# A change to a kernel

A Trainium2 kernel in raw Bass. Each change is traced through the code before it is run; then its result is given, and at the end why.

## The inputs

From the reference program:

~~~python
D_MODEL = 1024
BATCH = 1
SEQ = 512
DEPTH = 2
DA_HEADS = 8
DA_HEAD_DIM = 64
DA_WIDTH = DA_HEADS * 2 * DA_HEAD_DIM
SSD_WIDTH = D_MODEL
SSD_HEAD_DIM = 64
SSD_HEADS = SSD_WIDTH // SSD_HEAD_DIM
SSD_GROUPS = 2
SSD_STATE = 128
SSD_CONV = 4
SSD_CHUNK = 128
SSD_CONV_DIM = SSD_WIDTH + 2 * SSD_GROUPS * SSD_STATE
SW_HEADS = 16
SW_KV_HEADS = 2
SW_GQ = SW_HEADS // SW_KV_HEADS
SW_HEAD_DIM = 64
SW_WIDTH = SW_HEADS * SW_HEAD_DIM
SW_KV_WIDTH = SW_KV_HEADS * SW_HEAD_DIM
WINDOW = 128
Q_BLOCK = 128
EPS = 1e-5
N_EVEN = (DEPTH + 1) // 2
N_ODD = DEPTH // 2
EVEN_IN = 4 * DA_WIDTH + SSD_WIDTH + SSD_CONV_DIM + SSD_HEADS
EVEN_SPLITS = [DA_WIDTH, 2 * DA_WIDTH, 3 * DA_WIDTH, 4 * DA_WIDTH,
               4 * DA_WIDTH + SSD_WIDTH, 4 * DA_WIDTH + SSD_WIDTH + SSD_CONV_DIM]
ODD_IN = 2 * SW_WIDTH + 2 * SW_KV_WIDTH
ODD_SPLITS = [SW_WIDTH, SW_WIDTH + SW_KV_WIDTH, SW_WIDTH + 2 * SW_KV_WIDTH]
DEPTH_2 = 1
HEAD_DIM = 64
SB_HEADS = 4
DSA_HEADS = 4
NSA_HEADS = 4
def setup_inputs(seed=0):
    out = dict(first_inputs(seed))
    for name, value in second_inputs(seed + 1).items():
        if name != "x":
            out[name + "_2"] = value
    return out
def setup_inputs(seed=0):
    import zlib
    import numpy as np
    out = dict(_drawn_inputs(seed))
    spreads = {}
    factors = {'conv_b_a': 2.788,
     'ssd_norm_a': 3.955,
     'lambda_q1_a': 8.0,
     'lambda_k1_a': 8.0,
     'lambda_k2_a': 2.8,
     'subln_a': 6.812,
     'norm_c': 7.126,
     'b_in_c': 4.336,
     'cmp_pos_k_2': 8.0,
     'cmp_pos_v_2': 3.475,
     'norm_mem_q_2': 8.0,
     'norm_mem_kv_2': 6.816,
     'sinks_c': 4.913,
     'norm_ffn_2': 8.0}
    for name, (base, spread) in spreads.items():
        noise = np.random.default_rng([zlib.crc32(name.encode()), seed]).standard_normal(out[name].shape)
        drawn = base * np.exp(spread * noise) if base else spread * noise
        out[name] = __import__('jax').numpy.asarray(drawn.astype(out[name].dtype))
    for name, factor in factors.items():
        out[name] = (out[name] * factor).astype(out[name].dtype)
    return out
~~~

## The kernel

This version passes the check below. Parts that the changes do not touch are left out, as marked.

~~~python
import math
from contextlib import ExitStack
import concourse.bass as bass
import numpy as np
from concourse import mybir
F32 = mybir.dt.float32
F32R = mybir.dt.float32r
ALU = mybir.AluOpType
ACT = mybir.ActivationFunctionType
AXX = mybir.AxisListType.X
P = 128
D = 1024
S = 512
NT = S // P
KD = D // P
# ... lines 16 to 20 left out
SW_H = 16
# ... lines 22 to 55 left out
START = {}
# ... lines 57 to 61 left out
def build(nc, w_dram, x_dram, mem_dram, const_dram, cols_dram, rows_dram, big_dram, out_dram):
    ctx = ExitStack()
    with ctx:
# ... lines 65 to 81 left out
        H_PLACE, HL_PLACE = take(KD * S), take(KD * S)
        h_hi = at("h_hi", [P, KD, S], F32R, H_PLACE)
        h_lo = at("h_lo", [P, KD, S], F32R, HL_PLACE)
# ... lines 85 to 93 left out
        ps = ctx.enter_context(nc.psum_tensor("ps", [P, 8, 512], F32))
# ... lines 95 to 97 left out
        def sem(name):
            stage_sems.append(nc.alloc_semaphore(name))
            return stage_sems[-1]
# ... lines 101 to 105 left out
        def const(name):
            a, w = CONSTS[name]
            return consts[:, a:a + w]
# ... lines 109 to 137 left out
        def stream(sp, n_cut):
            end = min(cut_before[0] + n_cut + RAW, N_UNITS)
            for u in range(issued[0], end):
                if u >= RAW:
                    sp.wait_ge(lo_ready, u - RAW + 1)
                sp.dma_start(raw[:, u % RAW, :], w_dram[u]).then_inc(raw_loaded[u % RAW], 16)
            issued[0] = max(issued[0], end)
# ... lines 145 to 150 left out
        def cut_low(eng, u):
            eng.wait_ge(hi_ready, u + 1)
            eng.tensor_tensor(cut_lo[:, u % CUT, :], raw[:, u % RAW, :], cut_hi[:, u % CUT, :].bitcast(F32),
                              ALU.subtract).then_inc(lo_ready, 1)
# ... lines 155 to 161 left out
        def run(*parts):
# ... lines 163 to 165 left out
                def _(sp):
                    for s in old_sems:
                        sp.sem_clear(s)
                    for p in parts:
                        p.sync(sp)
                    stream(sp, n_cut)
                    for p in parts:
                        p.store(sp)
                @block.tensor
                def _(pe):
                    for p in parts:
                        for _ in p.pe(pe) or ():
                            pass
                @block.scalar
                def _(act):
                    for p in parts:
                        for _ in p.act(act) or ():
                            pass
                @block.vector
                def _(dve):
                    for p in parts:
                        for _ in p.dve(dve) or ():
                            pass
                @block.gpsimd
                def _(pool):
                    for p in parts:
                        p.pool(pool)
            end_stage(n_cut)
        def end_stage(n_cut):
            cut_before[0] += n_cut
            first_unit[0] = cut_before[0] - 1
            for s in old_sems:
                nc.release_semaphore(s)
            old_sems.clear()
        class Part:
            cuts = 0
            def sync(self, sp):
                pass
            def store(self, sp):
                pass
            def pe(self, pe):
                pass
            def act(self, act):
                pass
            def dve(self, dve):
                pass
            def pool(self, pool):
                pass
# ... lines 214 to 222 left out
            def sync(self, sp):
                for t in range(NT):
                    sp.dma_start(x[:, t, :], x_dram[t * P:(t + 1) * P, :]).then_inc(x_tile[t], 16)
            def act(self, act):
                act.dma_start(consts[:, 0:P], const_dram[:, 0:P]).then_inc(const_loaded, 16)
                act.dma_start(cols[:, :], cols_dram).then_inc(small_loaded, 16)
                act.dma_start(rows[:, :], rows_dram.partition_broadcast(P)).then_inc(small_loaded, 16)
            def pe(self, pe):
                pe.wait_ge(const_loaded, 16)
            def dve(self, dve):
                dve.memset(neg_half, -0.5).then_inc(setup_chain, 1)
            def pool(self, pool):
                pool.wait_ge(setup_chain, 1)
        class Lambda(Part):
            def act(self, act):
                act.wait_ge(lam_dots, 2)
                act.activation(small[:, 334:336], small[:, 332:334], ACT.Exp).then_inc(lam_exps, 1)
                act.activation(small[:, 336:352], row("a_log"), ACT.Exp).then_inc(lam_exps, 1)
                act.wait_ge(tables_loaded, 16)
# ... lines 242 to 257 left out
        class Norm(Part):
# ... lines 259 to 265 left out
            def act(self, act):
# ... lines 267 to 276 left out
                for k in range(KD):
                    act.wait_ge(self.turned, k + 1)
                    act.activation(h_hi[:, k, 0:self.n_tok], ps[:, k, 0:self.n_tok], ACT.Copy,
                                   scale=col(self.gain, k)).then_inc(self.out_hi, 1)
# ... lines 281 to 298 left out
            def pool(self, pool):
                for t in range(self.nt):
                    pool.wait_ge(self.mean, t + 1)
                    pool.tensor_tensor(rs[:, t:t + 1], ms[:, t:t + 1], neg_half[:, 0:1], ALU.pow)\
                        .then_inc(self.rooted, 1)
            def pe(self, pe):
                for t in range(self.nt):
                    pe.wait_ge(self.scaled, t + 1)
                    for k in range(KD):
                        last = pe.transpose(ps[:, k, t * P:(t + 1) * P], self.xs[:, t, k * P:(k + 1) * P], ident)
                        if t == self.nt - 1:
                            last.then_inc(self.turned, 1)
        class Projection(Part):
            def __init__(self, tag, stage, jobs, outs, nt=NT, banks=(0, 1, 2, 3, 4, 5, 6, 7), norm=None, low="dve"):
                self.done, self.out_act, self.out_dve = sem(tag + "_done"), sem(tag + "_out_act"), sem(tag + "_out_dve")
# ... lines 314 to 329 left out
            def bank(self, i, n):
                return ps[:, self.banks[i % len(self.banks)], 0:n]
            def emptied(self, pe, i):
                j = i - len(self.banks)
                if j >= 0:
                    who = self.outs[j][0]
                    n = sum(o[0] == who for o in self.outs[:j + 1])
                    pe.wait_ge(self.out_act if who == "act" else self.out_dve, n)
# ... lines 338 to 375 left out
            def act(self, act):
                for f in range(self.n + 1):
                    if f < self.n:
                        cut_high(act, self.u0 + f + 1)
                    for i, (who, what, dst, arg) in enumerate(self.outs):
# ... lines 381 to 383 left out
                        bank = self.bank(i, self.widths[i])
                        if what == "copy":
# ... lines 386 to 393 stand in the diff
                    if self.low == "dve" and f < self.n:
                        cut_low(dve, self.u0 + f + 1)
                    for i, (who, what, dst, arg) in enumerate(self.outs):
# ... lines 397 to 399 left out
                        bank = self.bank(i, self.widths[i])
                        if what == "copy":
                            dve.tensor_scalar(dst, bank, arg, None, ALU.mult).then_inc(self.out_dve, 1)
# ... lines 403 to 416 left out
                        elif what == "add_row":
                            dve.tensor_tensor(dst, bank, arg, ALU.add).then_inc(self.out_dve, 1)
                    yield
            def pool(self, pool):
                if self.low == "pool":
                    for f in range(1, self.n + 1):
                        cut_low(pool, self.u0 + f)
        class Combine(Part):
            def __init__(self, tag, stage, y, nk, x_back=0, before=None):
                self.done, self.out_dve = sem(tag + "_done"), sem(tag + "_out_dve")
# ... lines 427 to 430 left out
            def act(self, act):
                for k in range(1, self.cuts + 1):
                    cut_high(act, self.u0 + k)
# ... lines 434 to 448 left out
            def dve(self, dve):
                for k in range(1, self.cuts + 1):
                    cut_low(dve, self.u0 + k)
                if self.x_back:
                    dve.wait_ge(x_loaded, self.x_back)
                for b in range(8):
                    t, half = b // 2, b % 2
                    xv = x[:, t, half * 512:(half + 1) * 512]
                    dve.wait_ge(self.done, b + 1)
                    dve.tensor_tensor(xv, ps[:, b, :], xv, ALU.add).then_inc(self.out_dve, 1)
        class Turn(Part):
            def __init__(self, tag, src, dst, nk, gain=None, gate=None):
                self.turned, self.silued, self.gated, self.out_hi, self.out_lo = (
                    sem(tag + n) for n in ("_turned", "_silued", "_gated", "_out_hi", "_out_lo"))
                self.src, self.dst, self.nk, self.gate, self.silus_issued = src, dst, nk, gate, False
                self.gain = gain or (lambda k: 1.0)
            def pe(self, pe):
                for k in range(self.nk):
                    for t in range(NT):
                        last = pe.transpose(ps[:, k, t * P:(t + 1) * P], self.src(t, k), ident)
                    last.then_inc(self.turned, 1)
            def silus(self, act):
                self.silus_issued = True
                for k in range(self.nk):
                    act.activation(self.gate(k), self.gate(k), ACT.Silu).then_inc(self.silued, 1)
            def act(self, act):
                if self.gate and not self.silus_issued:
                    self.silus(act)
                for k in range(self.nk):
                    if self.gate:
                        act.wait_ge(self.gated, k + 1)
                        act.activation(self.dst(k)[0], self.gate(k), ACT.Copy).then_inc(self.out_hi, 1)
# ... lines 481 to 484 left out
            def dve(self, dve):
                for k in range(self.nk):
# ... lines 487 to 491 left out
                    else:
                        dve.wait_ge(self.out_hi, k + 1)
                        dve.scalar_tensor_tensor(self.dst(k)[1], ps[:, k, :], self.gain(k),
                                                 self.dst(k)[0].bitcast(F32), ALU.mult, ALU.subtract)\
                           .then_inc(self.out_lo, 1)
            def pool(self, pool):
                for k in range(self.nk if self.gate else 0):
                    pool.wait_ge(self.out_hi, k + 1)
                    pool.tensor_tensor(self.dst(k)[1], self.gate(k), self.dst(k)[0].bitcast(F32),
# ... lines 501 to 507 stand in the diff
            NP = 4
            LAG = 3 if maps == 2 else 4
            NPT = LAG - 1
            fills = fill.n if fill else 0
            def first_turn(step):
                return min(step, n) * fill.pe_turns // n
            def turns(step):
# ... lines 515 to 523 left out
            scored, lifted, maxed, expd, mixed, turned, pT_out, valued, out_done, dve_chain, esunk, squared = (
                sem(tag + "_" + m) for m in names)
            def score(i, m):
# ... lines 527 to 530 left out
            def pT(i):
                a = (i % NPT) * 512
                return big_row[:, a:a + 512] if maps == 2 else scr[:, 2048 + a:2560 + a]
            def stat(first, i, m=None):
                a = first + (2 * (i % 4) if maps == 2 else i % 8)
                return small[:, a:a + maps] if m is None else small[:, a + m:a + m + 1]
            NMAX, DEN, RDEN, ESINK, RATIO = 300, 308, 316, 324, 354
# ... lines 538 to 551 stand in the diff
                            if i >= NS:
                                pe.wait_ge(lifted, i - NS + 1)
                            for m in range(maps):
# ... lines 555 to 561 stand in the diff
                            if i >= nb_t:
                                pe.wait_ge(pT_out, i - nb_t + 1)
# ... lines 564 to 567 left out
                        if step >= LAG:
# ... lines 569 to 577 left out
                    for _ in filler or ():
                        pass
# ... lines 580 to 588 stand in the diff
                            if "sink" in u:
                                act.activation(stat(ESINK, i), u["sink"], ACT.Exp, bias=stat(NMAX, i))\
                                   .then_inc(esunk, 1)
                            for m in range(maps):
# ... lines 593 to 603 left out
                        if squares and step >= LAG + 2:
# ... lines 605 to 608 left out
                            act.activation(junk[:, :], u["out"], ACT.Square, accum_out=squares(i))\
                               .then_inc(squared, 1)
                    for _ in filler or ():
                        pass
                @block.vector
# ... lines 614 to 619 stand in the diff
                        dve.wait_ge(dve_chain, links[0])
                    for step in range(n + LAG + 1):
                        if step > LAG:
                            i, u = step - LAG - 1, units[step - LAG - 1]
                            if maps == 1:
# ... lines 625 to 630 left out
                                    link(dve.tensor_tensor(stat(RDEN, i), stat(RDEN, i), u["gate"], ALU.mult))
# ... lines 632 to 638 left out
                        if step < n:
# ... lines 640 to 647 left out
                                    last = dve.scalar_tensor_tensor(prob(i, m), u["mask"], u["slope"], score(i, m),
                                                                    ALU.mult, ALU.add)
                            last.then_inc(lifted, 1)
                            dve.wait_ge(lifted, i + 1)
                            for m in range(maps):
# ... lines 653 to 655 left out
                                last = dve.tensor_tensor(stat(NMAX, i), stat(NMAX, i), u["neg_sink"], ALU.min)
                            last.then_inc(maxed, 1)
# ... lines 658 to 664 stand in the diff
                            link(dve.reciprocal(stat(RDEN, i), stat(DEN, i)))
                            link(dve.scalar_tensor_tensor(stat(RATIO, i, 0), stat(DEN, i, 0), neg_lam,
                                                          stat(RDEN, i, 1), ALU.mult, ALU.mult))
# ... lines 668 to 673 stand in the diff
            return ap[:, t * P:(t + 1) * P]
        Q, K, V, G, Z, XBC = 0, 4096, 8192, 12288, 16384, 20480
        qT, kT, gT = part(Q, [8, S]), part(K, [8, S]), part(G, [8, S])
        v_tok, z_tok = part(V, [NT, D]), part(Z, [NT, D])
        xbc = part(XBC, [12, S])
# ... lines 679 to 682 left out
        for tok, what in ((v_tok, "copy"), (z_tok, "silu")):
# ... lines 684 to 691 left out
        conv_chain = sem("conv_chain")
# ... lines 693 to 695 left out
        units = []
        for h in range(DA_H):
            for t in range(NT):
                w = (t + 1) * P
                units.append(dict(q=[token(qT[m * 64:m * 64 + 64, h, :], t) for m in range(2)],
                                  k=[kT[m * 64:m * 64 + 64, h, 0:w] for m in range(2)], w=w,
                                  mask=const("alibi")[:, S - w:S], slope=2.0 ** -(h + 1),
# ... lines 703 to 708 left out
        sl_mean, sl_rooted, sl_scaled, silu_done = (
            sem(m) for m in ("sl_mean", "sl_rooted", "sl_scaled", "silu_done"))
        dt_turned, dt_chain, dt_biased, dt_exp, dt_ln, dta_ready = (
            sem(m) for m in ("dt_turned", "dt_chain", "dt_biased", "dt_exp", "dt_ln", "dta_ready"))
        heads_a = y_a[:, :, :].rearrange("p t (g w) -> p (t g) w", w=P)
        class DtAndScale(Part):
            def pe(self, pe):
                for t in range(NT):
                    last = pe.transpose(ps[:, 7, t * 16:(t + 1) * 16], dt_T[0:16, t * P:(t + 1) * P],
                                        ident[0:16, 0:16])
                last.then_inc(dt_turned, 1)
            def act(self, act):
                nabs = small[:, 784:848]
                act.wait_ge(dt_biased, 1)
                act.activation(nabs, nabs, ACT.Exp).then_inc(dt_exp, 1)
                act.wait_ge(dt_exp, 1)
                act.activation(nabs, nabs, ACT.Ln, bias=1.0).then_inc(dt_ln, 1)
                for j in range(12):
                    act.activation(xbc[:, j, :], xbc[:, j, :], ACT.Silu).then_inc(silu_done, 1)
            def pool(self, pool):
                pool.wait_ge(sl_mean, 1)
                for t in range(NT):
                    pool.tensor_tensor(rs[:, t * 8:t * 8 + 8], ms[:, t * 8:t * 8 + 8], neg_half[:, 0:8], ALU.pow)\
                        .then_inc(sl_rooted, 1)
            def scale(self, eng, t):
# ... lines 734 to 737 left out
            def dve(self, dve):
                v, nabs, relu = small[:, 720:784], small[:, 784:848], small[:, 848:912]
                dve.tensor_scalar(ms[:, 0:32], ss[:, 0:32], 1.0 / P, EPS_A, ALU.mult, ALU.add).then_inc(sl_mean, 1)
                dve.wait_ge(dt_turned, 1)
                dve.tensor_tensor(v.rearrange("p (t h) -> p t h", t=NT),
                                  ps[:, 7, 0:64].rearrange("p (t h) -> p t h", t=NT),
                                  row("dt_bias").unsqueeze(1).broadcast_to([P, NT, 16]), ALU.add).then_inc(dt_chain, 1)
# ... lines 745 to 759 left out
            def pe(self, pe):
                pe.wait_ge(sl_scaled, NT)
                pe.wait_ge(xs_out_act, 5)
                pe.wait_ge(xs_out_dve, 5)
                pe.wait_ge(decays_ready, 1)
                pe.wait_ge(cb_masked, 2)
# ... lines 766 to 821 left out
            def act(self, act):
                for i in range(0, 10, 2):
                    act.wait_ge(turned_x, i + 1)
                    act.activation(xs_dst(i), ps[:, i % 5, :], ACT.Copy).then_inc(xs_out_act, 1)
                turn_a.silus(act)
                act.wait_ge(decay_sums, 1)
                act.activation(decays, ps[:, 5, 0:192], ACT.Exp).then_inc(decays_ready, 1)
# ... lines 829 to 842 left out
            def pool(self, pool):
                pool.wait_ge(dta_ready, 1)
                make_dstr(pool, 0)
                make_dstr(pool, 1)
                pool.wait_ge(xs_out_act, 4)
                pool.wait_ge(xs_out_dve, 4)
                times_dt(pool, NT - 1, xdt_pool)
# ... lines 850 to 982 left out
            def sync(self, sp):
                sp.wait_ge(y_done, 8)
                sp.dma_start(x[:, :, :], x_dram.rearrange("(t p) d -> p t d", p=P)).then_inc(x_loaded, 16)
                sp.dma_start(big_row[:, :], big_dram[0, :].partition_broadcast(P)).then_inc(big_loaded, 16)
            def pool(self, pool):
                pool.wait_ge(gs_mean, 1)
                pool.tensor_tensor(rs[:, 0:8], ms[:, 0:8], neg_half[:, 0:8], ALU.pow).then_inc(gs_rooted, 1)
            def dve(self, dve):
                dve.wait_ge(sd_squared, 8)
                dve.tensor_scalar(ms[:, 0:8], ss[:, 0:8], 1.0 / 512, EPS_A, ALU.mult, ALU.add).then_inc(gs_mean, 1)
                dve.wait_ge(gs_rooted, 1)
                for i in range(5):
                    dve.tensor_scalar(groups_b[:, i, :], groups_b[:, i, :], rs[:, i:i + 1], None, ALU.mult)\
                       .then_inc(gs_scaled, 1)
            def act(self, act):
                act.wait_ge(gs_rooted, 1)
                for i in range(5, 8):
                    act.activation(groups_b[:, i, :], groups_b[:, i, :], ACT.Copy, scale=rs[:, i:i + 1])\
                       .then_inc(gs_scaled_act, 1)
            def pe(self, pe):
                pe.wait_ge(gs_scaled, 5)
                pe.wait_ge(gs_scaled_act, 3)
                pe.wait_ge(y_out, 8)
                pe.wait_ge(st_out, 8)
# ... lines 1007 to 1020 left out
        fill_c = Projection("in_c2", "in_c2", [("F",)] * 8,
                            [("dve", "bias", gT[:, j, :], (col("bg", j), 1.0)) for j in range(8)],
                            banks=(6, 7), low="pool")
        units = []
        for h in range(SW_H):
            kv, hp = h // 8, (h % 2) * 64
            for t in range(NT):
                lo = max(t - 1, 0) * P
                w = (t + 1) * P - lo
                units.append(dict(q=[token(qT[hp:hp + 64, h // 2, :], t)], k=[kT[hp:hp + 64, kv, lo:lo + w]], w=w,
                                  mask=const("sw")[:, 2 * P - w:], slope=2.0 ** (-8.0 * (h + 1) / SW_H),
# ... lines 1032 to 1036 left out
        turn_c = Turn("oc", lambda t, k: o_tok[:, t, k * P:(k + 1) * P], lambda k: (h_hi[:, k, :], h_lo[:, k, :]), 8,
                      gate=lambda k: gT[:, k, :])
# ... lines 1039 to 1046 left out
            def act(self, act):
                for t in range(NT):
                    act.wait_ge(*self.x_ready(t))
                    act.activation(scr[:, t * D:(t + 1) * D], x[:, t, :], ACT.Square, accum_out=ss[:, 32 + t:33 + t])\
                       .then_inc(self.squared, 1)
            def pool(self, pool):
                for t in range(NT):
                    pool.wait_ge(self.mean, t + 1)
                    pool.tensor_tensor(rs[:, 32 + t:33 + t], ms[:, 32 + t:33 + t], neg_half[:, 0:1], ALU.pow)\
                        .then_inc(self.rooted, 1)
# ... lines 1057 to 1075 left out
        ft = part(0, [15, S])
        tv = part(7680, [NT, 512])
        gm = part(9728, [24, S])
        o_abc = part(22016, [NT, 768])
        jobs = [("F",)] * 15 + [("T", 512, 2)]
        outs = []
        for j in range(15):
            scale = 0.125 if j in (0, 1, 4, 5, 11, 12) else 1.0
# ... lines 1084 to 1086 left out
        swapped, sin_done, cos_done, rope_done, gates_done, widx_done = (
# ... lines 1088 to 1103 left out
        with nc.Block() as block:
            @block.sync
            def _(sp):
                stream(sp, fill_m2.n)
            @block.gpsimd
            def _(pool):
                for j in range(11):
                    hp = P if j < 10 else 64
# ... lines 1112 to 1119 left out
            def _(pe):
                filler = fill_m2.pe(pe)
# ... lines 1122 to 1137 left out
                for h in range(4):
# ... lines 1139 to 1147 left out
                    for b in range(NT):
                        bank = z_bank(3, b)
# ... lines 1150 to 1165 left out
            def _(act):
                filler = fill_m2.act(act)
                def log_term(h):
                    for b in range(NT):
                        act.wait_ge(sb_z, 4 * h + 4)
                        act.activation(nab[:, b, b * P:S], z_bank(0, b), ACT.Abs).then_inc(sb_nabs, 1)
                    for b in range(NT):
                        act.wait_ge(sb_nabs, 4 * h + b + 1)
                        act.activation(nab[:, b, b * P:S], nab[:, b, b * P:S], ACT.Exp, scale=-1.0).then_inc(sb_exp, 1)
                    for b in range(NT):
                        act.wait_ge(sb_exp, 4 * h + b + 1)
                        act.activation(nab[:, b, b * P:S], nab[:, b, b * P:S], ACT.Ln, bias=1.0).then_inc(sb_ln, 1)
# ... lines 1178 to 1180 left out
                for h in range(4):
# ... lines 1182 to 1184 left out
                    for b in range(NT):
# ... lines 1186 to 1188 left out
                        act.activation(sb_p[:, b, b * P:S], z_bank(3, b), ACT.Exp).then_inc(sb_w, 1)
# ... lines 1190 to 1193 left out
            def _(dve):
                filler = fill_m2.dve(dve)
                def softplus(h):
                    spl = spls[h % 2]
                    for b in range(NT):
# ... lines 1199 to 1201 left out
                        dve.scalar_tensor_tensor(spl[:, b, b * P:S], z_bank(0, b), 0.0, nab[:, b, b * P:S],
                                                 ALU.max, ALU.add).then_inc(sb_sp, 1)
                        dve.wait_ge(sb_sp, 4 * h + b + 1)
                        dve.tensor_tensor(spl[:, b, b * P:(b + 1) * P], spl[:, b, b * P:(b + 1) * P],
                                          const("strict01"), ALU.mult).then_inc(sb_mask, 1)
                for j in range(11):
                    hp = P if j < 10 else 64
# ... lines 1209 to 1214 left out
                    dve.tensor_tensor(ft[0:hp, j, :], ft[0:hp, j, :], tmp, ALU.add).then_inc(rope_done, 1)
# ... lines 1216 to 1221 left out
                for h in range(4):
# ... lines 1223 to 1226 left out
                    for t in range(NT):
                        dve.wait_ge(sb_o, 4 * h + 4)
                        dve.tensor_copy(o_abc[:, t, h * 64:(h + 1) * 64], sb_out_bank(t)).then_inc(sb_out, 1)
                for _ in filler:
                    pass
        end_stage(fill_m2.n)
        sel = arena[:, 25088:26624]
        sel_at = (None, 0, 256, 640)
        relu_at = ((), (0, 256, 512, 768), (1024, 1408, 1792, 2176), (2560, 3072, 3584, 0))
# ... lines 1236 to 1242 stand in the diff
            return scr[:, relu_at[t][h]:relu_at[t][h] + (t + 1) * P]
        blocks = part(1024, [32, 32])
# ... lines 1245 to 1251 left out
        cm_zero, cm_diag, cm_blocks, cm_hi, cm_lo, cm_hid, cm_gelu, cm_turned, cm_hidden, cm_two, cm_out = (
            sem(m) for m in ("cm_zero", "cm_diag", "cm_blocks", "cm_hi", "cm_lo", "cm_hid", "cm_gelu", "cm_turned",
                             "cm_hidden", "cm_two", "cm_out"))
        def make_blocks(pool):
# ... lines 1256 to 1258 left out
            src = ft[:, 10, :].rearrange("p (n j) -> p j n", j=16)
            for half in range(2):
                pool.tensor_tensor(blocks[:, half * 16:half * 16 + 16, 0:N_CMP], src[:, :, half:half + N_CMP],
                                   col("pos", half * 16, 16).unsqueeze(2).broadcast_to([P, 16, N_CMP]),
# ... lines 1263 to 1282 stand in the diff
                        i = 4 * (t - 1) + h
                        hp = (h % 2) * 64
                        if i >= 6:
# ... lines 1286 to 1296 stand in the diff
                    act.wait_ge(ix_scored, i + 1)
                    if i == 11:
# ... lines 1299 to 1326 stand in the diff
                        dve.wait_ge(ix_top, tops + 1)
# ... lines 1328 to 1335 stand in the diff
            u0 = START["cmp"]
            def pe(self, pe):
                pe.wait_ge(cm_lo, 1)
                for q in range(4):
                    w = unit(pe, self.u0 + q)
# ... lines 1341 to 1358 left out
            def act(self, act):
                act.activation(block_hi[:, :, :], blocks, ACT.Copy).then_inc(cm_hi, 1)
                for q in range(1, 5):
                    cut_high(act, self.u0 + q)
                    yield
                act.wait_ge(cm_hid, 1)
                for j in range(2):
                    act.activation(gelued[:, j * P:(j + 1) * P], ps[0:32, 6 + j, 0:P], ACT.Gelu_apprx_tanh)\
                       .then_inc(cm_gelu, 1)
# ... lines 1368 to 1385 left out
            def pool(self, pool):
                for q in range(1, 5):
                    cut_low(pool, self.u0 + q)
        units = []
        for t in range(NT):
            w = (t + 1) * P
            for h in range(4):
                hp = (h % 2) * 64
                units.append(dict(q=[ft[hp:hp + 64, h // 2, t * P:(t + 1) * P]], k=[ft[hp:hp + 64, 6, 0:w]], w=w,
                                  mask=selected(t) if t else const("causal")[:, S - w:S], slope=1.0,
# ... lines 1396 to 1400 left out
        cs_scored, cs_chain, cs_shifted, cs_exp, cs_prob, cs_turned, cs_pT, cs_valued, cs_out = (
            sem(m) for m in cs_names)
# ... lines 1403 to 1412 left out
        mem_kT, mem_v = part(25088, [2, 256]), part(25600, [2, 256])
        with nc.Block() as block:
            @block.tensor
            def _(pe):
                for i in range(16):
                    t, h = i // 4, i % 4
                    hp = (h % 2) * 64
# ... lines 1420 to 1437 left out
            def _(act):
                norm = norm_kv.act(act)
                next(norm)
                act.wait_ge(cs_shifted, 1)
                act.activation(cs_flat, cs_flat, ACT.Exp).then_inc(cs_exp, 1)
                for _ in norm:
                    pass
                act.wait_ge(cs_turned, 1)
                act.activation(cs_turned_p, ps[:, 4, :], ACT.Copy).then_inc(cs_pT, 1)
            @block.gpsimd
            def _(pool):
                norm_kv.pool(pool)
            @block.vector
            def _(dve):
# ... lines 1452 to 1462 left out
                dve.tensor_tensor(cs_p, cs_p, per_row(cs_max), ALU.subtract).then_inc(cs_shifted, 1)
# ... lines 1464 to 1470 left out
                gate = tv[:, :, 452:464].rearrange("p t (h g) -> p t h g", g=3)[:, :, :, 0]
                den4 = cs_den.rearrange("p (t h) -> p t h", t=NT)
                link(dve.tensor_tensor(den4, den4, gate, ALU.mult))
                dve.tensor_tensor(cs_p, cs_p, per_row(cs_den), ALU.mult).then_inc(cs_prob, 1)
                for _ in norm:
# ... lines 1476 to 1499 stand in the diff
                      lambda k: (o_parts[0][:, k, :], o_parts[1][:, k, :]), 6)
        up_done, up_gated, up_added, merged_hi, merged_lo = (
            sem(m) for m in ("up_done", "up_gated", "up_added", "merged_hi", "merged_lo"))
        m_sum = scr[:, 0:4096].rearrange("p (j s) -> p j s", j=8)
        m_new = part(6144, [4, S])
        class Up(Part):
            cuts, nk = 6, 8
            u0 = START["up"]
# ... lines 1508 to 1510 left out
            def pe(self, pe):
                pe.wait_ge(turn_o.out_lo, 6)
                for i in range(24):
                    half, br, j = i // 12, i // 4 % 3, i % 4
                    if j == 0:
                        w = unit(pe, self.u0 + i // 4)
                    if i >= 8:
                        pe.wait_ge(up_gated, i - 7)
                    for k in range(2):
                        at_w = (2 * j + k) * P
                        a, z = product(pe, ps[:, i % 8, :], [v[:, at_w:at_w + P] for v in w],
                                       [v[:, 2 * br + k, :] for v in o_parts], k == 0, k == 1)
# ... lines 1523 to 1525 left out
            def act(self, act):
                for f in range(1, 6):
                    cut_high(act, self.u0 + f)
# ... lines 1529 to 1539 stand in the diff
                    tile = 4 * half + j
                    if j == 0 and i < 20:
                        cut_low(dve, self.u0 + i // 4 + 1)
# ... lines 1543 to 1550 stand in the diff
                for j in range(4, 8):
# ... lines 1552 to 1559 stand in the diff
                    half, br, j = i // 12, i // 4 % 3, i % 4
                    if br == 0:
                        continue
                    tile = 4 * half + j
                    pool.wait_ge(up_gated, i + 1)
                    if br == 2:
# ... lines 1566 to 1576 left out
        units = []
        for h in range(4):
            hp = (h % 2) * 64
            for t in range(NT):
                units.append(dict(q=[mem_q[hp:hp + 64, h // 2, t * P:(t + 1) * P]], k=[mem_kT[hp:hp + 64, h // 2, :]],
                                  w=256, mask=None, slope=1.0, v=[mem_v[:, b, h * 64:(h + 1) * 64] for b in range(2)],
                                  dv=64, out=o_mem[:, t, h * 64:(h + 1) * 64]))
# ... lines 1584 to 1592 left out
        class FeedForward(Part):
            done, silu, prod, hi, lo = (sem(m) for m in ("ff_done", "ff_silu", "ff_prod", "ff_hi", "ff_lo"))
            cuts = 2 * NFF
            u0 = START["ffn_in"]
# ... lines 1597 to 1609 left out
            def act(self, act):
                for j in range(NFF + 1):
# ... lines 1612 to 1618 left out
                    if j:
                        act.wait_ge(self.prod, j)
                        act.activation(ff[0][:, j - 1, :], prod_of[:, (j - 1) % 3, :], ACT.Copy).then_inc(self.hi, 1)
# ... lines 1622 to 1672 left out
def kernel(**inputs):
# ... lines 1674 to 1676 left out
    stream = []
# ... lines 1678 to 1725 left out
        for br in range(3):
# ... lines 1727 to 1763 left out
~~~

## The check

Each version is built for the chip and then run in the instruction-level simulator with its race detector on. The run must end, and the outputs must be finite and agree with the reference within bounds. A version can fail by a data race, a semaphore race, a deadlock, NaN or inf, wrong values, a read of memory that it has not written, or a refusal by the build. The simulator fills memory that was never written with NaN and refuses most reads of bytes that still belong to an earlier tile.

## Change 1, to the kernel above

~~~diff
--- before.py
+++ after.py
@@ -386,8 +386,8 @@
                             act.activation(dst, bank, ACT.Copy, scale=arg).then_inc(self.out_act, 1)
                         elif what == "silu":
                             act.activation(dst, bank, ACT.Silu).then_inc(self.out_act, 1)
-                        elif what == "sigmoid":
-                            act.activation(dst, bank, ACT.Sigmoid).then_inc(self.out_act, 1)
+                        elif what == "tanh":
+                            act.activation(dst, bank, ACT.Tanh, scale=arg).then_inc(self.out_act, 1)
                     yield
             def dve(self, dve):
                 for f in range(self.n + 1):
@@ -501,7 +501,7 @@
                                        ALU.subtract).then_inc(self.out_lo, 1)
             def banks_read(self):
                 return (self.gated, self.nk) if self.gate else (self.out_lo, self.nk)
-        def attend(tag, units, maps=1, fill=None, squares=None):
+        def attend(tag, units, maps=1, fill=None, squares=None, lead=None):
             n = len(units)
             t_bank, nb_t, o_bank, nb_o = (2, 2, 4, 2) if maps == 1 else (4, 1, 5, 1)
             NS = 2
@@ -538,14 +538,20 @@
             with nc.Block() as block:
                 @block.sync
                 def _(sp):
+                    if lead:
+                        lead.sync(sp)
                     stream(sp, fills)
                 @block.gpsimd
                 def _(pool):
-                    if fill:
+                    if lead:
+                        lead.pool(pool, fill)
+                    elif fill:
                         fill.pool(pool)
                 @block.tensor
                 def _(pe):
                     filler = fill.pe(pe) if fill else None
+                    if lead:
+                        lead.pe(pe, filler)
                     for step in range(n + LAG):
                         if step < n:
                             i, u = step, units[step]
@@ -555,7 +561,7 @@
                                 last = pe.matmul(score(i, m), u["q"][m], u["k"][m], start=True, stop=True)
                             last.then_inc(scored, 1)
                         for _ in range(pe_turns(step)):
-                            next(filler)
+                            next(filler, None)
                         if 2 <= step < n + 2:
                             i, u = step - 2, units[step - 2]
                             pe.wait_ge(mixed if maps == 2 else expd, i + 1)
@@ -580,9 +586,11 @@
                 @block.scalar
                 def _(act):
                     filler = fill.act(act) if fill else None
+                    if lead:
+                        lead.act(act, filler)
                     for step in range(n + (LAG + 2 if squares else 2)):
                         for _ in range(turns(step)):
-                            next(filler)
+                            next(filler, None)
                         if step < n:
                             i, u = step, units[step]
                             act.wait_ge(maxed, i + 1)
@@ -614,6 +622,11 @@
                 def _(dve):
                     links = [0]
                     filler = fill.dve(dve) if fill else None
+                    beside = lead.dve(dve, filler) if lead else None
+                    def beside_turns(step):
+                        return (min(step + 1, n) * lead.turns // n - min(step, n) * lead.turns // n) if lead else 0
+                    if lead:
+                        next(beside)
                     def link(ins):
                         links[0] += 1
                         ins.then_inc(dve_chain, 1)
@@ -658,7 +671,9 @@
                         if fill and step == 0:
                             fill.prepare(dve)
                         for _ in range(turns(step)):
-                            next(filler)
+                            next(filler, None)
+                        for _ in range(beside_turns(step)):
+                            next(beside, None)
                         if maps == 2 and 1 <= step <= n:
                             i, u = step - 1, units[step - 1]
                             dve.wait_ge(expd, i + 1)
@@ -668,6 +683,8 @@
                             dve.scalar_tensor_tensor(prob(i, 0), prob(i, 1), stat(RATIO, i, 0), prob(i, 0),
                                                      ALU.mult, ALU.add).then_inc(mixed, 1)
                     for _ in filler or ():
+                        pass
+                    for _ in beside or ():
                         pass
             end_stage(fills)
         def token(ap, t):
@@ -1236,7 +1253,7 @@
         ix_scored, ix_relu, ix_sum, ix_top, ix_sel, gate_m2 = (
             sem(m) for m in ("ix_scored", "ix_relu", "ix_sum", "ix_top", "ix_sel", "gate_m2"))
         fill_m3 = Projection("in_m3", "in_m3", [("F",)] * 14,
-                             [("act", "sigmoid", gm[:, 10 + j, :], 1.0) for j in range(14)], banks=(6, 7), low="pool")
+                             [("act", "tanh", gm[:, 10 + j, :], 0.5) for j in range(14)], banks=(6, 7), low="pool")
         def selected(t):
             return sel[:, sel_at[t]:sel_at[t] + (t + 1) * P]
         def relu_of(t, h):
@@ -1263,20 +1280,17 @@
                                    ALU.add).then_inc(cm_blocks, 1)
         mem_x = part(5632, [2, D])
         mem_loaded = sem("mem_loaded")
-        with nc.Block() as block:
-            @block.sync
-            def _(sp):
+        class Selection:
+            turns = 3 * P // 8 + 3
+            def sync(self, sp):
                 sp.dma_start(mem_x, mem_dram.rearrange("(t p) d -> p t d", p=P)).then_inc(mem_loaded, 16)
                 sp.dma_start(big_row[:, :], big_dram[1, :].partition_broadcast(P)).then_inc(big_loaded, 16)
-                stream(sp, fill_m3.n)
-            @block.gpsimd
-            def _(pool):
-                for f in range(1, fill_m3.n + 1):
-                    cut_low(pool, fill_m3.u0 + f)
+            def pool(self, pool, fill):
+                for f in range(1, fill.n + 1):
+                    cut_low(pool, fill.u0 + f)
                     if f == 7:
                         make_blocks(pool)
-            @block.tensor
-            def _(pe):
+            def pe(self, pe, filler):
                 for t in range(1, NT):
                     w = (t + 1) * P
                     for h in range(4):
@@ -1286,11 +1300,11 @@
                             pe.wait_ge(ix_relu, i - 5)
                         pe.matmul(ps[:, i % 6, 0:w], ft[hp:hp + 64, 2 + h // 2, t * P:(t + 1) * P],
                                   ft[hp:hp + 64, 7, 0:w], start=True, stop=True).then_inc(ix_scored, 1)
-                for _ in fill_m3.pe(pe):
-                    pass
-            @block.scalar
-            def _(act):
-                filler = fill_m3.act(act)
+                for _ in range(KD):
+                    next(filler)
+                pe.wait_ge(ix_relu, 12)
+                pe.wait_ge(gates_fixed, 1)
+            def act(self, act, filler):
                 next(filler)
                 for i in range(12):
                     t, h = 1 + i // 4, i % 4
@@ -1299,28 +1313,31 @@
                         act.wait_ge(ix_sum, 4)
                     act.activation(relu_of(t, h), ps[:, i % 6, 0:(t + 1) * P], ACT.Relu).then_inc(ix_relu, 1)
                 for t in range(NT):
-                    act.activation(tv[:, t, 452:464], tv[:, t, 452:464], ACT.Sigmoid).then_inc(gates_done, 1)
+                    act.activation(tv[:, t, 452:464], tv[:, t, 452:464], ACT.Tanh, scale=0.5).then_inc(gates_done, 1)
+                for j in range(10):
+                    act.activation(gm[:, j, :], gm[:, j, :], ACT.Tanh, scale=0.5).then_inc(gate_m2, 1)
+            def dve(self, dve, filler):
+                sums = tops = 0
                 next(filler)
-                for j in range(10):
-                    act.activation(gm[:, j, :], gm[:, j, :], ACT.Sigmoid).then_inc(gate_m2, 1)
-                for _ in filler:
-                    pass
-            @block.vector
-            def _(dve):
-                sums = tops = 0
                 for t in range(1, NT):
                     w = (t + 1) * P
-                    score = selected(t)
                     acc = const("causal")[:, S - w:S]
                     for h in range(4):
                         dve.wait_ge(ix_relu, 4 * (t - 1) + h + 1)
                         if sums % 4:
                             dve.wait_ge(ix_sum, sums)
-                        dve.scalar_tensor_tensor(score, relu_of(t, h), tv[:, t, 448 + h:449 + h], acc,
+                        dve.scalar_tensor_tensor(selected(t), relu_of(t, h), tv[:, t, 448 + h:449 + h], acc,
                                                  ALU.mult, ALU.add).then_inc(ix_sum, 1)
                         sums += 1
-                        acc = score
-                    dve.wait_ge(ix_sum, sums)
+                        acc = selected(t)
+                dve.wait_ge(gates_done, NT)
+                dve.tensor_scalar(tv[:, :, 452:464], tv[:, :, 452:464], 1.0, 0.5, ALU.add, ALU.mult)\
+                   .then_inc(gates_fixed, 1)
+                dve.wait_ge(gates_fixed, 1)
+                yield
+                dve.wait_ge(ix_sum, sums)
+                for t in range(1, NT):
+                    score = selected(t)
                     for r in range(P // 8):
                         top = small[:, 912 + 8 * (r % 2):920 + 8 * (r % 2)]
                         dve.max(top, score).then_inc(ix_top, 1)
@@ -1328,8 +1345,22 @@
                         dve.match_replace(score, top, score, -3.0e38).then_inc(ix_top, 1)
                         dve.wait_ge(ix_top, tops + 2)
                         tops += 2
+                        yield
                     dve.tensor_scalar(score, score, -2.0e38, NEG, ALU.is_gt, ALU.mult).then_inc(ix_sel, 1)
-        end_stage(fill_m3.n)
+                    yield
+        gates_fixed = sem("gates_fixed")
+        units = []
+        for j, (kt, vo) in enumerate(((8, 320), (9, 384))):
+            for t in range(NT):
+                w = (t + 1) * P
+                for h in range(4):
+                    hp = (h % 2) * 64
+                    units.append(dict(q=[ft[hp:hp + 64, 4 + h // 2, t * P:(t + 1) * P]], k=[ft[hp:hp + 64, kt, 0:w]],
+                                      w=w, mask=const("causal")[:, S - w:S], slope=1.0,
+                                      v=[tv[:, b, vo:vo + 64] for b in range(t + 1)], dv=64,
+                                      out=o_abc[:, t, 512 + h * 64:512 + (h + 1) * 64],
+                                      gate=tv[:, t, 453 + j + 3 * h:454 + j + 3 * h], add=j == 1))
+        attend("swa", units, fill=fill_m3, lead=Selection())
         class Compression(Part):
             n = cuts = 4
             pe_turns, starts = 32, range(0, 32, 8)
@@ -1476,24 +1507,13 @@
                     pass
                 for i in range(2):
                     dve.wait_ge(cs_valued, i + 1)
-                    dve.tensor_copy(o_abc[:, 2 * i:2 * i + 2, 512:768],
-                                    ps[:, 2 + i, :].rearrange("p (t d) -> p t d", t=2)).then_inc(cs_out, 1)
-        units = []
-        for j, (kt, vo) in enumerate(((8, 320), (9, 384))):
-            for t in range(NT):
-                w = (t + 1) * P
-                for h in range(4):
-                    hp = (h % 2) * 64
-                    units.append(dict(q=[ft[hp:hp + 64, 4 + h // 2, t * P:(t + 1) * P]], k=[ft[hp:hp + 64, kt, 0:w]],
-                                      w=w, mask=const("causal")[:, S - w:S], slope=1.0,
-                                      v=[tv[:, b, vo:vo + 64] for b in range(t + 1)], dv=64,
-                                      out=o_abc[:, t, 512 + h * 64:512 + (h + 1) * 64],
-                                      gate=tv[:, t, 453 + j + 3 * h:454 + j + 3 * h], add=True))
-        attend("swa", units, fill=Projection(
+                    dve.tensor_tensor(o_abc[:, 2 * i:2 * i + 2, 512:768], ps[:, 2 + i, :].rearrange("p (t d) -> p t d", t=2),
+                                      o_abc[:, 2 * i:2 * i + 2, 512:768], ALU.add).then_inc(cs_out, 1)
+        fill_kv = Projection(
             "mem_kv", "mem_kv", [("F",)] * 2 + [("T", 256, 4)],
             [("act", "copy", mem_kT[:, 0, :], 1.0), ("dve", "copy", mem_kT[:, 1, :], 1.0),
-             ("act", "copy", mem_v[:, 0, :], 1.0), ("dve", "copy", mem_v[:, 1, :], 1.0)],
-            nt=2, banks=(6, 7), low="pool"))
+             ("act", "copy", mem_v[:, 0, :], 1.0), ("dve", "copy", mem_v[:, 1, :], 1.0)], nt=2, banks=(6, 7))
+        run(fill_kv)
         o_parts = halves("o_abc", ARENA, ARENA + 3072, 6)
         recycle()
         turn_o = Turn("om", lambda t, k: o_abc[:, t, k * P:(k + 1) * P],
@@ -1529,11 +1549,11 @@
                     if f == 4:
                         for j in range(4):
                             act.wait_ge(up_added, 5 + j)
-                            act.activation(h_hi[:, j, :], m_sum[:, j, :], ACT.Copy).then_inc(merged_hi, 1)
+                            act.activation(h_hi[:, j, :], m_sum[:, j, :], ACT.Copy, scale=0.5).then_inc(merged_hi, 1)
                 cut_high(act, self.u0 + 6)
                 for j in range(4, 8):
                     act.wait_ge(up_added, 9 + j)
-                    act.activation(h_hi[:, j, :], m_sum[:, j, :], ACT.Copy).then_inc(merged_hi, 1)
+                    act.activation(h_hi[:, j, :], m_sum[:, j, :], ACT.Copy, scale=0.5).then_inc(merged_hi, 1)
             def dve(self, dve):
                 for i in range(24):
                     half, br, j = i // 12, i // 4 % 3, i % 4
@@ -1543,8 +1563,8 @@
                     dve.wait_ge(up_done, i + 1)
                     if i >= 8 and br:
                         dve.wait_ge(up_added, 8 * half + 4 * br - 8 + j + 1 if br == 2 else 8 * half - 4 + j + 1)
-                    dve.tensor_tensor(m_new[:, j, :] if br else m_sum[:, tile, :], ps[:, i % 8, :],
-                                      gm[:, 8 * br + tile, :], ALU.mult).then_inc(up_gated, 1)
+                    dve.scalar_tensor_tensor(m_new[:, j, :] if br else m_sum[:, tile, :], gm[:, 8 * br + tile, :],
+                                             1.0, ps[:, i % 8, :], ALU.add, ALU.mult).then_inc(up_gated, 1)
                     if i >= 20:
                         self.low(dve, i - 20)
                 cut_low(dve, self.u0 + 6)
@@ -1552,8 +1572,8 @@
                     self.low(dve, j)
             def low(self, dve, j):
                 dve.wait_ge(merged_hi, j + 1)
-                dve.tensor_tensor(h_lo[:, j, :], m_sum[:, j, :], h_hi[:, j, :].bitcast(F32), ALU.subtract)\
-                   .then_inc(merged_lo, 1)
+                dve.scalar_tensor_tensor(h_lo[:, j, :], m_sum[:, j, :], 0.5, h_hi[:, j, :].bitcast(F32), ALU.mult,
+                                         ALU.subtract).then_inc(merged_lo, 1)
             def pool(self, pool):
                 added = 0
                 for i in range(24):
~~~

### Trace

1. Inventory, in diff order.
- `Projection.act`: "sigmoid" becomes "tanh" with `scale=arg`.
- `attend`: new `lead`, called on sync, pool, PE, ACT and DVE. `next(filler, None)` replaces `next(filler)`. A `beside` generator is drained at the end.
- `fill_m3`: outs to gm 10..23 use tanh at 0.5.
- The selection block becomes class `Selection`: PSUM banks 0-5, `scr`, `sel`, small 912:928, and semaphores ix_*, gates_done, gate_m2 and the new gates_fixed.
- `attend("swa")` moves ahead of Compression, with `fill_m3` and `add=j == 1`.
- The compressed branch now adds into o_abc 512:768.
- mem_kv becomes `run(fill_kv)` with the default `low="dve"`.
- `Up`: (gm+1)*ps, then 0.5 at the merge and in `low`.

2. Algebra. sigmoid(x) = 0.5*(1+tanh(x/2)). gm 0..9 get `ACT.Tanh, scale=0.5` in place and gm 10..23 get arg 0.5. Each product is (1+tanh)*ps, twice the old one. Every term of m_sum is doubled. Both ACT copies of tiles 0-3 and 4-7 carry `scale=0.5`, and `low` computes m_sum*0.5 - h_hi. All eight tiles are covered. The token gates get `1.0, 0.5, ALU.add, ALU.mult`, a true sigmoid, so `tv` readers see the old meaning.

3. Operands. The Up instruction has gm in SBUF and one PSUM input, which VectorE accepts; the Trainium skill's limit is one PSUM tensor input. The new o_abc add also has one PSUM and one SBUF input, each shaped [P, 2, 256]. Tanh shares the exp set on ScalarE, and any table load is placed by the compiler.

4. PSUM handover. Does attention write score banks while selection scores are unread? Lead PE writes `ps[:, i % 6, ...]` for i = 0..11. For i = 6 it waits ix_relu 1, and for i = 11 ix_relu 6. Attention uses score banks 0,1 (`NS = 2`), transpose banks 2,3 and output banks 4,5, all first written after `pe.wait_ge(ix_relu, 12)`. The filler uses 6,7 only. No bank is shared early.

5. Start-up cycle? PE: 12 scores, 8 filler turns, then ix_relu 12 and gates_fixed 1. The filler turns need unit u0+1: its high cut is ACT's first `next(filler)`, its low cut is pool's f=1. ACT then runs 12 relus; i=11 waits ix_sum 4, which DVE reaches after relu 4. Then come four gate tanhs and ten gm tanhs. DVE waits relu 12 and gates_done 4 (`NT`), increments gates_fixed and yields. None of these waits on attention's own semaphores. The start resolves.

6. Filler phase in the loop. fill_m3 has 14 jobs; eight PE turns each fits Compression's 32 turns with starts every 8, so 112 turns over n = 32, or 3.5 a step. PE is 8 turns ahead, ACT one ahead. At step 0, ACT's f=1 cuts unit 2 and evicts job 0, already computed by PE's eight lead turns. PE's step-0 turns start job 1, needing unit 2, cut by ACT before its `maxed` wait. Middle: start 56 lies in step 16 (first_turn 56 to 59); ACT runs f=8, evicting job 7, whose last turn is absolute 63 = 8+55, before that step. Last: start 104 lies in step 29 (101 to 105); ACT runs f=14 and waits for job 13, absolute turn 111 = 8+103, reached in that step's PE turns. Those need only score 29 before them, with lifted 28, which DVE supplies from earlier work. Surplus turns fall into the `None` default. The phase matches the old relation shifted by one job. The exact body of `turns` is left out.

7. `beside` count. After the first yield: 3*(16+1) = 51 yields, and turns = 3*128//8+3 = 51. The remainder is drained by `for _ in beside`. Each round waits ix_top tops+1, then tops+2, so `max` and `match_replace` stay ordered when interleaved. The first `max` follows `wait_ge(ix_sum, 12)`. Top slots are small 912:928; the printed attention statistics start at 300..354 and stay far below.

8. scr overlap. relu_of(3,3) is scr 0:512 and relu_of(3,0) is 2560:3072; pT takes 2048:3584. Can ACT overwrite a relu tile that DVE still reads? All twelve DVE reads precede the gates_fixed instruction in the strict FIFO DVE queue, and DVE waits on that completion before attention. ACT's exps and the pT work follow through `maxed`. That wait closes it. prob's address is left out, but DVE's mask instructions come after the same wait.

9. Arena. blocks is 1024:2048, i.e. ft 2,3; swa reads ft 4,5 (2048:3072), 8 and 9 (4096:5120). mem_x is 5632:7680. sel is 25088:26624, o_abc 22016:25088. Values come from tv 320:448, apart from the gates at 452:464. big_row is reloaded during the stage, but with maps=1 pT lives in scr. No printed overlap. The Compression and cs scratch places are left out, so an overlap with o_abc columns 512:768 cannot be examined.

10. First write of o_abc 512:768. For j=0 `add` is False, so the first pass should store; j=1 adds 16 units later; the compressed branch then adds. A truth test of `add` gives that; a key test would add onto the older data in those bytes. The testing line is left out. Sum order changes only rounding.

11. Weights and h. Unit order stays in_m3, cmp, mem_kv, up. fill_m3 reads h before norm_kv overwrites it; fill_kv runs in a block after norm_kv. With low="dve", DVE issues cut_low(f+1) before evicting what is ready at f, and ACT likewise cuts high first, so PE never lacks a unit. `run` drives its generators fully. mem_kT over sel is written after the masks' last use, as that attention stage is earlier.

12. gates_fixed is created before `attend` is called, and is incremented once with waits of 1 only. The added PE wait is harmless.

13. Weighing: no fault follows from printed lines. The riskiest new access is attention's use of scr and banks 0-5 right after selection, closed by `pe.wait_ge(ix_relu, 12)` and `dve.wait_ge(gates_fixed, 1)`. Remaining doubt lies in how `add` is tested and in unseen scratch over o_abc. The forecast is a pass.

Verdict before the run: it passes the check (chance of passing: 80 in 100).

### Result

The version deadlocked.

~~~text
DeadlockException: Deadlock detected!
simulate(): machine quiescent with 10 timeline(s) still parked — deadlock:
  Core 0: PE waits for DVE, DVE waits for ACT, ACT waits for PE.
  Core 0: PE is stuck at I-12188 (EventSemaphore, just before kernel.py:159): mem_kv_out_dve (Sem177) is 0 and must be >= 1. DVE I-12264 (TensorScalarPtr, kernel.py:402) would add 1, but comes 1 instruction after I-12262, where DVE is stuck; 1 more instruction would add to it.
  Core 0: DVE is stuck at I-12262 (TensorTensor, kernel.py:153): hi_ready (Sem103) is 146 and must be >= 147. ACT I-12249 (Activation, kernel.py:150) would add 1, but ACT is stuck at it; 84 more instructions would add to it.
  Core 0: ACT is stuck at I-12249 (Activation, kernel.py:150): weights_used (Sem105) is 144 and must be >= 145. PE I-12189 (Matmult, kernel.py:159) would add 1, but comes 1 instruction after I-12188, where PE is stuck; 85 more instructions would add to it.
  Core 0: PL is stuck at I-12285 (EventSemaphore, just before kernel.py:1587): barrier_Pool_Activation_PE_DVE_SP_gather (Sem96) is 0 and must be >= 4. ACT I-12276 (Drain, just before kernel.py:483) would add 1, b
~~~

## Trying a fix

PE waits for mem_kv_out_dve 1; DVE waits in `cut_low` for hi_ready 147, unit 146; ACT's cut waits for weights_used 145, which PE's next matmul would add. The rest is cut off. With `banks=(6, 7)`, output 3 reuses output 1's bank, so `emptied` demands DVE's first eviction before, likely, the third unit starts. Without `low="pool"`, DVE first executes `cut_low(dve, self.u0 + f + 1)`, likely at f = 2; that cut needs ACT's high cut, and ACT needs PE to start the third unit: a circle. The change set it off by dropping `low="pool"`; step 11 missed the bank wait. A repair can free PE from that eviction. This separate run has no attention sharing PSUM, so the default eight banks remove the reuse and keep DVE cutting.

~~~diff
--- before.py
+++ after.py
@@ -1513,5 +1513,5 @@
             "mem_kv", "mem_kv", [("F",)] * 2 + [("T", 256, 4)],
             [("act", "copy", mem_kT[:, 0, :], 1.0), ("dve", "copy", mem_kT[:, 1, :], 1.0),
-             ("act", "copy", mem_v[:, 0, :], 1.0), ("dve", "copy", mem_v[:, 1, :], 1.0)], nt=2, banks=(6, 7))
+             ("act", "copy", mem_v[:, 0, :], 1.0), ("dve", "copy", mem_v[:, 1, :], 1.0)], nt=2)
         run(fill_kv)
         o_parts = halves("o_abc", ARENA, ARENA + 3072, 6)
~~~

Four outputs occupy banks 0 to 3, so `emptied` gets j below 0 each time and adds no wait. PE can start the third unit, ACT and DVE can cut the next, and DVE then evicts output 1. The separate blocks keep the neighbouring users of those banks apart. The remaining risk is a later fault hidden by the deadlock, chiefly the doubled gate algebra in `Up` or the first store of o_abc. Chance of passing: 88 in 100.

The patched version passed the check.

The pass confirms that removing the bank reuse cures the fault, with no order added; it was not run on a chip. It gives up the confinement to banks 6 and 7, while DVE keeps the low cuts. Restoring `low="pool"` would be another place to mend, untested here. The third unit and f = 2 were inferred partly from left-out lines, and the run does not test them.

## Why change 1 failed

Each in-order queue held the increment that another one needed behind its own unmet wait; the code and the message together show this. The Trainium skill's PSUM page calls the ScalarE and VectorE queues strict FIFO, and a chip would hang too (not run). Before the change `low="pool"` kept the subtracts on Pool's queue, so no cut stood ahead of DVE's eviction.

The trace in hindsight. Step 11 went wrong. It saw that "With low="dve", DVE issues cut_low(f+1) before evicting what is ready at f" and concluded "so PE never lacks a unit". It treated early cuts as safe and never evaluated `emptied` for `banks=(6, 7)`, so it did not ask whether PE could need an eviction queued behind a cut that needs PE's own release.

The printed code showed two legs of the cycle: the bank wait from `j = i - len(self.banks)`, and `cut_low` ahead of the `tensor_scalar` that increments `out_dve`. The third leg, ACT's wait on `weights_used`, is in lines left out, so only the message shows it; the printed lines were enough to raise the question. Step 13 carried the error on: it put the riskiest access and the remaining doubt elsewhere and forecast a pass.

Steps 5 and 6 also place the weights one unit late, without effect on this fault. `Compression` and `Up` begin at unit `self.u0` while cutting from `self.u0 + 1`, so a stage's first unit was cut by the stage before. By the same numbering the eight lead turns of `fill_m3` need unit u0, not u0+1, and its job 1 needs u0+1, not u0+2; the body of `Projection.pe` is left out.

`fill_m3` keeps both `banks=(6, 7)` and `low="pool"`, and all its outputs are evicted by ACT; step 6's conclusion does not carry over to `fill_kv`. The patched version passed, so the doubts that the trace kept about `add` and about scratch over o_abc hid no second fault that the check finds.

To carry over. When a projection's low cuts move from Pool to VectorE while it still recycles few PSUM banks, evaluate each `emptied` wait. Check that the eviction it needs is not queued behind a cut that depends on weights PE releases only after that wait.
